# A change to a kernel

A Trainium2 kernel in raw Bass. Each change is traced through the code before it is run; then its result is given, and at the end why.

## The inputs

From the reference program:

~~~python
D_MODEL = 1024
BATCH = 1
SEQ = 256
DEPTH = 2
CHUNK = 64
Q_BLOCK = 128
PLE_DIM = 256
MLA_HEADS = 4
MLA_NOPE = 64
MLA_ROPE = 32
MLA_V = 64
MLA_Q_RANK = 192
MLA_KV_RANK = 128
ROPE_THETA = 10000.0
DIFF_HEADS = 4
DIFF_QK = 64
DIFF_V = 2 * DIFF_QK
SB_HEADS = 4
SB_D = 64
REL_BUCKETS = 32
REL_MAX_DIST = 128
N_EXPERTS = 16
N_GROUPS = 4
EXPERTS_PER_GROUP = N_EXPERTS // N_GROUPS
TOP_K = 2
D_EXPERT = 512
MLA_IN = MLA_Q_RANK + MLA_KV_RANK + MLA_ROPE
DIFF_IN = 2 * DIFF_HEADS * 2 * DIFF_QK + DIFF_HEADS * DIFF_V
SB_IN = 3 * SB_HEADS * SB_D
D_IN = MLA_IN + DIFF_IN + SB_IN
D_MIX = MLA_HEADS * MLA_V + DIFF_HEADS * DIFF_V + SB_HEADS * SB_D
DEEPNORM_ALPHA = (2 * DEPTH) ** 0.25
DEEPNORM_BETA = (8 * DEPTH) ** -0.25
EPS = 1e-5
NEG_INF = -1e30
N_META = 16
GRID_W = 64
BLOCK = 128
FRONT_PAD = BLOCK - N_META
EPS_2 = 1e-6
D_FF = 4 * D_MODEL
A_HEADS = 4
A_DK = 128
A_DV = 128
A_CHUNK = 64
A_CONV = 5
A_QKW = A_HEADS * A_DK
A_VW = A_HEADS * A_DV
B_HEADS = 8
B_KV = 2
def setup_inputs(seed=0):
    out = dict(first_inputs(seed))
    for name, value in second_inputs(seed + 1).items():
        if name != "x":
            out[name + "_2"] = value
    return out
def setup_inputs(seed=0):
    import zlib
    import numpy as np
    out = dict(_drawn_inputs(seed))
    spreads = {}
    factors = {'mla_q_norm': 8.0,
     'mla_kv_norm': 4.355,
     'attn_norm_g_2': 3.746,
     'a_out_norm_g_2': 6.909,
     'b_q_norm_g_2': 8.0,
     'b_k_norm_g_2': 8.0,
     'b_sink_2': 8.0,
     'c_q_norm_g_2': 8.0,
     'c_k_norm_g_2': 8.0}
    for name, (base, spread) in spreads.items():
        noise = np.random.default_rng([zlib.crc32(name.encode()), seed]).standard_normal(out[name].shape)
        drawn = base * np.exp(spread * noise) if base else spread * noise
        out[name] = __import__('jax').numpy.asarray(drawn.astype(out[name].dtype))
    for name, factor in factors.items():
        out[name] = (out[name] * factor).astype(out[name].dtype)
    return out
~~~

## The kernel

This version passes the check below. Parts that the changes do not touch are left out, as marked.

~~~python
import concourse.bass as bass
from concourse import mybir
from contextlib import ExitStack
import numpy as np
import math
F32 = mybir.dt.float32
I32 = mybir.dt.int32
ALU = mybir.AluOpType
ACT = mybir.ActivationFunctionType
AX = mybir.AxisListType
P = 128
DM = 1024
KC = DM // P
S = 256
NT = S // P
DEPTH = 2
CHUNK = 64
PLE = 256
NEG = -1e30
EPS = 1e-5
ALPHA = float((2 * DEPTH) ** 0.25)
MLA_H, MLA_NOPE, MLA_ROPE, MLA_V, MLA_QR, MLA_KVR = 4, 64, 32, 64, 192, 128
MLA_QK = MLA_NOPE + MLA_ROPE
HALF = MLA_ROPE // 2
MLA_IN = MLA_QR + MLA_KVR + MLA_ROPE
DIFF_H, DIFF_QK, DIFF_V = 4, 64, 128
DIFF_W = DIFF_H * 2 * DIFF_QK
SB_H, SB_D = 4, 64
SB_W = SB_H * SB_D
COL_DQ = MLA_IN
COL_DK = COL_DQ + DIFF_W
COL_DV = COL_DK + DIFF_W
COL_SQ = COL_DV + DIFF_H * DIFF_V
COL_SV = COL_SQ + 2 * SB_W
NE, NG, EPG, DE = 16, 4, 4, 512
FC = DE // P
CAP = 64
ROUNDS = S // CAP
JOBS = NE + 1
TWO_PI_PARTS = (6.28125, 0.0019350051879882812, 3.019916050561733e-07)
PI_IN = 3.1415925
T5_EDGES = [(14, -90), (13, -63), (12, -45), (11, -31), (10, -22), (9, -15), (8, -11)] \
    + [(b, -b) for b in range(7, -1, -1)] \
    + [(16 + n, n) for n in range(1, 9)] + [(25, 12), (26, 16), (27, 23), (28, 32), (29, 46), (30, 64), (31, 91)]
NEDGE = len(T5_EDGES)
N_META, GRID_W, LEVELS = 16, 64, 7
NT2 = NT + 1
LT = S + N_META
EPS2 = 1e-6
D_FF = 4 * DM
A_H, A_D, A_CONV = 4, 128, 5
A_W = A_H * A_D
NA = 3 * A_H
B_H, B_KV, B_HD, B_WIN = 8, 2, 64, 128
B_QW, B_KVW = B_H * B_HD, B_KV * B_HD
C_H, C_KV, C_HD = 8, 2, 128
C_QW, C_KVW = C_H * C_HD, C_KV * C_HD
GRP = 4
CONV_IN = LT + A_CONV - 1
BA = 4 * A_H
KVB = BA + 2 * B_KVW
TOKP = NT2 * P
def rows(t):
    return P if t < NT else N_META
def cols(t):
    return slice(t * P, t * P + rows(t))
def const_tables():
    parts, at, n = [], {}, 0
    def add(name, a):
        nonlocal n
        a = np.asarray(a, np.float32)
        if a.ndim == 1:
            a = np.tile(a[None], (P, 1))
        at[name] = (n, a.shape[1])
        parts.append(a)
        n += a.shape[1]
# ... lines 77 to 87 left out
    add("iota_desc", np.tile(NE - np.arange(NE), NT))
# ... lines 89 to 92 left out
        half, blk = r >> lev & 1, r >> (lev + 1)
# ... lines 94 to 115 left out
EDGE_BUCKETS = [b for b, _ in sorted(T5_EDGES, key=lambda x: x[1])]
NSLOT = 6
SLOT_W = 4096
def program(nc, A, out):
    ctx = ExitStack()
    with ctx:
        def sb(name, n, dt=F32):
            return ctx.enter_context(nc.sbuf_tensor(name, [P, n], dt))
        def sem(name):
            return ctx.enter_context(nc.semaphore(name))
        ps = ctx.enter_context(nc.psum_tensor("ps", [P, 8, 512], F32))
        ring = sb("ring", NSLOT * SLOT_W)
        consts = sb("consts", CONST1)
        h_t = sb("h", 3 * DM)
        hT_t = sb("hT", KC * 272)
        y_t = sb("y", NT * DM)
        ln_par = sb("ln_par", 2 * DM)
        bias_t = sb("bias", DIFF_H * 384)
        arena = sb("arena", 14000)
        small = sb("small", 754)
        prm = sb("prm", MLA_QR + MLA_KVR + DIFF_V + 4 * DIFF_QK)
        ones = sb("ones", P)
        small2 = sb("small2", 671)
        def C(name):
            a, n = CAT[name]
            if a < CONST1:
                return consts[:, a:a + n]
            return ln_par[:, a - CONST1:a - CONST1 + n] if a < CONST2 else bias_t[:, a - CONST2:a - CONST2 + n]
        ident = C("ident")
        h = h_t[:, :].rearrange("p (t d) -> p t d", d=DM)
        hT = hT_t[:, 0:KC * S].rearrange("p (k s) -> p k s", s=S)
        y = y_t[:, :].rearrange("p (t d) -> p t d", d=DM)
        ln_g, ln_b = ln_par[:, 0:DM], ln_par[:, DM:2 * DM]
        bias = bias_t[:, :].rearrange("p (h w) -> p h w", h=DIFF_H)
        def slot(n, k):
            w = SLOT_W // k
            return ring[:, n * SLOT_W:(n + 1) * SLOT_W].rearrange("p (k w) -> p k w", w=w)
        def view(a, n, **kw):
            v = arena[:, a:a + n]
            if kw:
                pat = kw.pop("pat")
                v = v.rearrange(pat, **kw)
            return v
# ... lines 159 to 177 left out
        pick = [view(2048 + i * NT * CAP, NT * CAP, pat="p (t s) -> p t s", t=NT) for i in range(2)]
        pick_gate = [view(2304 + i * NT * CAP, NT * CAP, pat="p (t s) -> p t s", t=NT) for i in range(2)]
        pick_gateT = [view(2560 + i * NT * P, NT * P, pat="p (t s) -> p t s", t=NT)[0:CAP] for i in range(2)]
        xT = [view(3072 + i * KC * CAP, KC * CAP, pat="p (k s) -> p k s", k=KC) for i in range(2)]
        sil = view(4096, DE)[0:CAP]
        hid = view(4608, DE)[0:CAP]
        zero_f = view(5376, 256)
        zeros = zero_f.bitcast(mybir.dt.bfloat16)
        hidT = view(5120, FC * CAP, pat="p (f s) -> p f s", f=FC)
        got = view(9472, DM)[0:CAP]
        ple_sig = view(6144, NT * DM, pat="p (t d) -> p t d", d=DM)
        p_tok = view(8192, NT * PLE, pat="p (t d) -> p t d", d=PLE)
# ... lines 190 to 194 left out
        def tiny(n):
            a = free[0]
            free[0] += n
            return small[:, a:a + n]
# ... lines 199 to 205 left out
        mx, nm, sm, rs = tiny(16), tiny(16), tiny(16), tiny(16)
# ... lines 207 to 242 left out
        WORK2 = 2 * SLOT_W
        def work(a, n, **kw):
            v = ring[:, WORK2 + a:WORK2 + a + n]
            if kw:
                v = v.rearrange(kw.pop("pat"), **kw)
            return v
        def heads(v):
            return v.rearrange("p (h d) -> p h d", h=4)
        U_ = [[heads(work((2 * t + d) * 512, 512)) for d in range(2)] for t in range(NT2)]
        QKT = [[heads(work(3072 + (2 * t + d) * 512, 512)) for d in range(2)] for t in range(NT2)]
        AT = [heads(work(6144 + d * 2048, 512)) for d in range(2)]
        T_ = [heads(work(6656 + d * 2048, 512)) for d in range(2)]
        X_ = [heads(work(7168 + d * 2048, 512)) for d in range(2)]
        BT = [heads(work(7680 + d * 2048, 512)) for d in range(2)]
# ... lines 257 to 278 left out
        def tiny2(n):
            a = free2[0]
            free2[0] += n
            return small2[:, a:a + n]
# ... lines 283 to 295 left out
        ROW = 8 + 8 + A_D + 2 * B_HD + 8 + 2 * C_HD
        o_ = [0]
        def row_par(n):
            a = o_[0]
            o_[0] += n
            return prm[:, a:a + n]
# ... lines 302 to 330 left out
        slot_full = [sem(f"slot_full{i}") for i in range(NSLOT)]
# ... lines 332 to 358 left out
        picked_ready, rank_mm, crowd_ready = sem("picked_ready"), sem("rank_mm"), sem("crowd_ready")
        sel_ready, xg_mm, xg_ev, tr_mm, tr_ev = (sem(n) for n in ("sel_ready", "xg_mm", "xg_ev", "tr_mm", "tr_ev"))
        gu_mm, sil_ev, hid_ev, ht_mm, ht_ev = (sem(n) for n in ("gu_mm", "sil_ev", "hid_ev", "ht_mm", "ht_ev"))
        dn_mm, got_ev, sum_done = sem("dn_mm"), sem("got_ev"), sem("sum_done")
        out_done = sem("out_done")
        MOE_TURNS = NE // 2
        FF_TURNS = D_FF // 512 // 2
        AB_GROUPS = [(s, j, None, P) for s in range(3) for j in range(4)] \
            + [(s, None, t, n) for s, n in ((3, A_W), (4, B_QW), (5, KVB)) for t in range(NT2)]
        NAB = len(AB_GROUPS)
        AB_LAST = [max(i for i, g in enumerate(AB_GROUPS) if g[0] == s) + 1 for s in range(6)]
        C_GROUPS = [(4, t, 0) for t in range(NT)] + [(5, t, 512) for t in range(NT)] + [(0, t, C_QW) for t in range(NT2)]
        NCG = len(C_GROUPS)
        UNITS = [(t, d) for t in (2, 0, 1) for d in range(2)]
        LEVEL_STEPS = [(t, lev, d) for t in (2, 0, 1) for lev in range(1, 4 if t == 2 else LEVELS) for d in range(2)]
        SCAN = [(s, d, ((2, 0, 1), (1, 0, 2))[d][s]) for s in range(3) for d in range(2)]
        def last_level(t, lev):
            return lev == (3 if t == 2 else LEVELS - 1)
        ATT = [[(t, g) for t in range(NT2) for g in range(B_KV)], [(t, g) for t in range(NT) for g in range(C_KV)]]
        ATT_BASE = [0, len(ATT[0])]
# ... lines 379 to 385 left out
        FF_BASE = [ff_full, ff_full2]
        FF_TILES = [NT2, NT]
        FF_N = [LT, S]
        block = ctx.enter_context(nc.Block())
        U_GROUPS = [(0, None, t, MLA_IN) for t in range(NT)] \
# ... lines 391 to 393 left out
        NU = len(U_GROUPS)
        U_LAST = [max(i for i, g in enumerate(U_GROUPS) if g[0] == s) + 1 for s in range(6)]
        W_COLS = [(0, MLA_IN), (COL_DQ, DIFF_W), (COL_DK, DIFF_W), (COL_DV, 512), (COL_SQ, 2 * SB_W), (COL_SV, SB_W)]
        def rounds(eng, l, one_round, spare):
            eng.wait_ge(crowd_ready, l + 1)
            crowded = eng.value_load(crowd[0:1, 0:1].bitcast(I32), min_val=0, max_val=1)
            one_round(l * ROUNDS, 0)
            with eng.If(crowded == 1):
                with eng.Fori(1, ROUNDS) as r:
                    one_round(r + l * ROUNDS, r)
            with eng.Else():
                eng.drain()
                for s, n in spare:
                    eng.sem_inc(s, n * (ROUNDS - 1))
        @block.sync
        def _(sp):
            sp.dma_start(consts[:, :], A["consts"][:, 0:CONST1]).then_inc(const_load, 16)
            def wait_last_experts(l, n):
                last = l * ROUNDS * NE + NE - 2 + n // 3
                if n % 3 < 2:
                    sp.wait_ge(gu_mm, last + 1)
                else:
                    sp.wait_ge(dn_mm, 2 * last + 2)
            for l in range(DEPTH):
                for i, (c0, n) in enumerate(W_COLS):
# ... lines 419 to 422 left out
                    if i == 0:
                        o = KC * MLA_IN
                        sp.dma_start(ring[:, o:o + 384], A["mla_w_uq"][l, 0:P, :]).then_inc(slot_full[i], 16)
                        sp.dma_start(ring[0:MLA_QR - P, o + 384:o + 768], A["mla_w_uq"][l, P:MLA_QR, :]).then_inc(slot_full[i], 16)
                        sp.dma_start(ring[:, o + 768:o + 1280], A["mla_w_ukv"][l]).then_inc(slot_full[i], 16)
                for half in range(2):
                    if half == 0:
                        sp.wait_ge(mq_mm, 4 * (l + 1))
                    sp.wait_ge(u_mm, NU * l + U_LAST[half])
                    sp.dma_start(slot(half, KC), A["w_o"][l].rearrange("(k p) n -> p k n", p=P)[:, :, half * 512:half * 512 + 512]).then_inc(slot_full[half], 16)
                for half in range(2):
                    sp.wait_ge(u_mm, NU * l + U_LAST[2 + half])
                    sp.dma_start(slot(2 + half, KC), A["ple_gate"][l].rearrange("(k p) n -> p k n", p=P)[:, :, half * 512:half * 512 + 512]).then_inc(slot_full[2 + half], 16)
                sp.wait_ge(u_mm, NU * l + U_LAST[4])
                sp.dma_start(ring[:, 4 * SLOT_W:4 * SLOT_W + 2 * DM].rearrange("p (k n) -> p k n", n=DM),
# ... lines 438 to 440 left out
                for d in range(2):
                    for j, (name, k) in enumerate((("w_gate", KC), ("w_up", KC), ("w_down", FC))):
                        n = 3 * d + j
                        sp.wait_ge(*first_free[n])
                        sp.dma_start(slot(n, k), A[name][l, d].rearrange("(k p) n -> p k n", p=P)).then_inc(slot_full[n], 16)
                def expert_loads(R, r, first):
                    with sp.Fori(first, MOE_TURNS) as i:
                        for d in range(2):
                            for j, (name, k) in enumerate((("w_gate", KC), ("w_up", KC), ("w_down", FC))):
                                n = 3 * d + j
                                if j < 2:
                                    sp.wait_ge(gu_mm, i * 2 + R * NE + (d - 1))
                                else:
                                    sp.wait_ge(dn_mm, i * 4 + R * (2 * NE) + (2 * d - 2))
                                src = A[name][l].rearrange("e (k p) n -> e p k n", p=P)[bass.ds(i * 2 + d, 1)].rearrange("e p k n -> (e p) k n")
                                sp.dma_start(slot(n, k), src).then_inc(slot_full[n], 16)
                expert_loads(l * ROUNDS, 0, 1)
                sp.wait_ge(crowd_ready, l + 1)
                crowded = sp.value_load(crowd[0:1, 0:1].bitcast(I32), min_val=0, max_val=1)
                with sp.If(crowded == 1):
                    with sp.Fori(1, ROUNDS) as r:
                        expert_loads(r + l * ROUNDS, r, 0)
                    sp.wait_ge(dn_mm, 2 * NE * ROUNDS * (l + 1))
                with sp.Else():
                    for n in range(NSLOT):
                        sp.wait_ge(slot_full[n], fullm(l, n) + 16 * (MOE_TURNS - 1))
                        sp.sem_inc(slot_full[n], 16 * MOE_TURNS * (ROUNDS - 1))
            def cols_of(name, c0, n):
                return A[name].rearrange("(k p) n -> p k n", p=P)[:, :, c0:c0 + n]
            ab_cols = [0, A_W, 2 * A_W, 3 * A_W, 4 * A_W + BA]
            for i, c0 in enumerate(ab_cols):
                wait_last_experts(DEPTH - 1, i)
                sp.dma_start(slot(i, KC), cols_of("w_in_ab", c0, 512)).then_inc(slot_full[i], 16)
            wait_last_experts(DEPTH - 1, 5)
            w5 = ring[:, 5 * SLOT_W:5 * SLOT_W + KC * KVB].rearrange("p (k n) -> p k n", n=KVB)
            sp.dma_start(w5[:, :, 0:BA], cols_of("w_in_ab", 4 * A_W, BA)).then_inc(slot_full[5], 16)
            sp.dma_start(w5[:, :, BA:KVB], cols_of("w_in_ab", 4 * A_W + BA + B_QW, 2 * B_KVW)).then_inc(slot_full[5], 16)
            for half in range(2):
                sp.wait_ge(ab_mm, AB_LAST[half])
                sp.dma_start(slot(half, KC), cols_of("w_out_ab", half * 512, 512)).then_inc(slot_full[half], 16)
            def ff_load(L, j, n, d):
                if n % 2 == 0:
                    src = A["w_ff1"][L].rearrange("(k p) n -> p k n", p=P)[:, :, bass.ds(j * 512, 512)]
                    sp.dma_start(slot(2 * d, KC), src).then_inc(slot_full[2 * d], 16)
                else:
                    src = A["w_ff2"][L].rearrange("(j k p) n -> j p k n", p=P, k=4)[bass.ds(j, 1)].rearrange("j p k n -> (j p) k n")
                    sp.dma_start(slot(2 * d + 1, 4), src).then_inc(slot_full[2 * d + 1], 16)
            for L in range(DEPTH):
                if L == 0:
# ... lines 490 to 492 left out
                    for half in range(2):
                        sp.dma_start(slot(4 + half, KC), cols_of("w_qkv_c", half * 512, 512)).then_inc(slot_full[4 + half], 16)
                    sp.wait_ge(wo_mm, 3)
                    ff_load(L, 0, 0, 0)
                    sp.wait_ge(wo_mm, 6)
                    ff_load(L, 0, 1, 0)
                else:
# ... lines 500 to 503 left out
                    for half in range(2):
                        sp.wait_ge(c_mm, NT * (half + 1))
                        sp.dma_start(slot(4 + half, KC), cols_of("w_out_c", half * 512, 512)).then_inc(slot_full[4 + half], 16)
                    sp.wait_ge(c_mm, NCG)
                    ff_load(L, 0, 0, 0)
# ... lines 509 to 522 left out
        def _(pool):
            pool.memset(eps2, EPS2)
            pool.memset(ones[:, :], 1.0).then_inc(setup_done, 1)
        @block.tensor
        def _(pe):
            def mm(o, lhsT, rhs, a, z):
                return pe.matmul(o, lhsT, rhs, start=a, stop=z)
            def to_feature_major(src, n):
                for g in range(4):
                    t, c0 = g // 2, 4 * (g % 2)
                    for j in range(4):
                        ins = pe.transpose(ps[:, g, j * P:(j + 1) * P], src[:, t, (c0 + j) * P:(c0 + j + 1) * P], ident)
                    ins.then_inc(hT_mm, 1)
                pe.wait_ge(hT_ev, 4 * (n + 1))
# ... lines 537 to 539 left out
            for l in range(DEPTH):
# ... lines 541 to 564 left out
                for t in range(NT):
                    mm(ps[:, t, 0:384], cqT[:, 0, t * P:(t + 1) * P], ring[:, o:o + 384], True, False)
                    mm(ps[:, t, 0:384], cqT[0:MLA_QR - P, 1, t * P:(t + 1) * P], ring[0:MLA_QR - P, o + 384:o + 768], False, True).then_inc(mq_mm, 1)
                for t in range(NT):
                    mm(ps[:, 2 + t, :], ckT[:, t * P:(t + 1) * P], ring[:, o + 768:o + 1280], True, True).then_inc(mq_mm, 1)
                pe.wait_ge(u_ev, NU * (l + 1))
                pe.wait_ge(mla_q, l + 1)
# ... lines 572 to 581 left out
                def probs_times_v(n, t, src, v, dvw, out_bank):
                    for b in range(t + 1):
                        for hd in range(4):
                            ins = pe.transpose(ps[:, 6 + b, hd * P:(hd + 1) * P], src[:, hd, b * P:(b + 1) * P], ident)
                    ins.then_inc(pT_mm, 1)
                    pe.wait_ge(pT_ev, n + 1)
                    for hd in range(4):
                        for b in range(t + 1):
                            ins = mm(ps[:, out_bank, hd * dvw:(hd + 1) * dvw], pT[:, b, hd, :], v(b, hd), b == 0, b == t)
                    ins.then_inc(o_mm, 1)
# ... lines 592 to 681 left out
                def gather(d, G):
                    pe.wait_ge(sel_ready, G)
                    for c in range(KC):
                        for t in range(NT):
                            ins = mm(ps[:, 4, c * CAP:(c + 1) * CAP], h[:, t, c * P:(c + 1) * P], pick[d][:, t, :], t == 0, t == NT - 1)
                    ins.then_inc(xg_mm, 1)
                def transpose_pick(d):
                    for t in range(NT):
                        ins = pe.transpose(ps[0:CAP, 7, t * P:(t + 1) * P], pick_gate[d][:, t, :], ident)
                    ins.then_inc(tr_mm, 1)
                def expert_round(R, r):
                    gather(0, R * JOBS + 1)
                    transpose_pick(0)
                    with pe.Fori(0, MOE_TURNS) as i:
                        for d in range(2):
                            wg, wu, wd = slot(3 * d, KC), slot(3 * d + 1, KC), slot(3 * d + 2, FC)
                            pe.wait_ge(xg_ev, i * 2 + R * JOBS + (d + 1))
                            pe.wait_ge(tr_ev, i * 2 + R * JOBS + (d + 1))
                            for j, w in enumerate((wg, wu)):
                                pe.wait_ge(slot_full[3 * d + j], i * 16 + r * (16 * MOE_TURNS) + fullm(l, 3 * d + j))
                                for k in range(KC):
                                    ins = mm(ps[0:CAP, 6 + j, :], xT[d][:, k, :], w[:, k, :], k == 0, k == KC - 1)
                            ins.then_inc(gu_mm, 1)
                            gather(1 - d, i * 2 + R * JOBS + (d + 2))
                            pe.wait_ge(hid_ev, i * 2 + R * NE + (d + 1))
                            for f in range(FC):
                                ins = mm(ps[:, 6, f * CAP:(f + 1) * CAP], hid[:, f * P:(f + 1) * P], ident[0:CAP, 0:CAP], True, True)
                            ins.then_inc(ht_mm, 1)
                            transpose_pick(1 - d)
                            pe.wait_ge(slot_full[3 * d + 2], i * 16 + r * (16 * MOE_TURNS) + fullm(l, 3 * d + 2))
                            pe.wait_ge(ht_ev, i * 2 + R * NE + (d + 1))
                            for half in (1, 0):
                                if half == 0:
                                    pe.wait_ge(xg_ev, i * 2 + R * JOBS + (d + 2))
                                for f in range(FC):
                                    ins = mm(ps[0:CAP, 4 + half, :], hidT[:, f, :], wd[:, f, half * 512:half * 512 + 512], f == 0, f == FC - 1)
                                ins.then_inc(dn_mm, 1)
                            for half in (1, 0):
                                pe.wait_ge(got_ev, i * 4 + R * (2 * NE) + (2 * d + 2 - half))
                                for t in range(NT):
                                    mm(ps[:, 2 * t + half, :], pick_gateT[d][:, t, :], got[:, half * 512:half * 512 + 512], False, False)
                    pe.wait_ge(tr_ev, R * JOBS + JOBS)
                rounds(pe, l, expert_round, ((xg_mm, JOBS), (tr_mm, JOBS), (gu_mm, NE), (ht_mm, NE), (dn_mm, 2 * NE)))
                for g in range(4):
                    mm(ps[:, g, :], zeros[:, 0:P], zeros[:, 0:512], False, True).then_inc(sum_done, 1)
            def normed_T(n, hn):
                for t in range(NT2):
                    pe.wait_ge(un_ready, NT2 * n + t + 1)
                    for c in range(KC):
                        b, o = (2 * t + c // 4, (c % 4) * P) if t < NT else (4, c * N_META)
                        ins = pe.transpose(ps[:, b, o:o + rows(t)], un[0:rows(t), t, c * P:(c + 1) * P], ident[0:rows(t), 0:rows(t)])
                        if t == NT and c == KC - 1 or t < NT and c % 4 == 3:
                            ins.then_inc(uT_mm, 1)
                pe.wait_ge(uT_ev, 5 * (n + 1))
# ... lines 736 to 751 left out
                def score(i):
                    t, g = steps[i]
                    if i > 0:
                        pe.wait_ge(s2_ready, base + i)
                    for hd in range(GRP):
                        ins = mm(ps[0:tile_rows(t), hd, 0:LT], q(t, g, hd), k(g), True, True)
                    ins.then_inc(s2_mm, 1)
# ... lines 759 to 946 left out
        def _(act):
            chain = [0]
            def link(ins):
                ins.then_inc(act_chain, 1)
                chain[0] += 1
                act.wait_ge(act_chain, chain[0])
            def copy(o, i, scale=1.0):
                return act.activation(o, i, ACT.Copy, scale=scale)
# ... lines 955 to 958 left out
            def load_prm(l):
                o = 0
                for name, n in (("mla_q_norm", MLA_QR), ("mla_kv_norm", MLA_KVR), ("diff_subln", DIFF_V),
                                ("diff_lambda_q1", 64), ("diff_lambda_k1", 64), ("diff_lambda_q2", 64), ("diff_lambda_k2", 64)):
                    act.dma_start(prm[:, o:o + n], A[name][l].partition_broadcast(P)).then_inc(prm_load, 16)
                    o += n
            def load_ln(n):
                l, which = n // 2, n % 2 + 1
                act.dma_start(ln_g, A[f"ln{which}_g"][l].partition_broadcast(P)).then_inc(ln_load, 16)
                act.dma_start(ln_b, A[f"ln{which}_b"][l].partition_broadcast(P)).then_inc(ln_load, 16)
            def feature_major(n):
                for g in range(4):
                    t, c0 = g // 2, 4 * (g % 2)
                    act.wait_ge(hT_mm, 4 * n + g + 1)
                    copy(hT[:, c0:c0 + 4, t * P:(t + 1) * P], ps[:, g, :].rearrange("p (c s) -> p c s", c=4)).then_inc(hT_ev, 1)
            load_prm(0)
            load_ln(0)
# ... lines 976 to 978 left out
            for l in range(DEPTH):
# ... lines 980 to 1009 left out
                def prob_T(n, t):
                    act.wait_ge(pT_mm, n + 1)
                    for b in range(t + 1):
                        ins = copy(pT[:, b, :, :].rearrange("p h q -> p (h q)"), ps[:, 6 + b, :])
                    ins.then_inc(pT_ev, 1)
# ... lines 1015 to 1041 left out
                for t in range(NT):
                    act.wait_ge(sbo_mm, 2 * l + t + 1)
                    copy(y[:, t, DM - SB_W:DM], ps[:, t, 0:SB_W]).then_inc(sbo_ev, 1)
                feature_major(3 * l + 1)
                act.wait_ge(prm_used, l + 1)
# ... lines 1047 to 1061 left out
                    act.activation(ple_sig[:, t, half * 512:half * 512 + 512], ps[:, g, :], ACT.Sigmoid).then_inc(ple_ev, 1)
                def gathered(d, G):
                    act.wait_ge(xg_mm, G)
                    copy(xT[d].rearrange("p k s -> p (k s)"), ps[:, 4, :]).then_inc(xg_ev, 1)
                def expert_round(R, r):
                    gathered(0, R * JOBS + 1)
                    with act.Fori(0, MOE_TURNS) as i:
                        for d in range(2):
                            act.wait_ge(gu_mm, i * 2 + R * NE + (d + 1))
                            act.activation(sil, ps[0:CAP, 6, :], ACT.Silu).then_inc(sil_ev, 1)
                            gathered(1 - d, i * 2 + R * JOBS + (d + 2))
                            act.wait_ge(ht_mm, i * 2 + R * NE + (d + 1))
                            copy(hidT.rearrange("p f s -> p (f s)"), ps[:, 6, 0:FC * CAP]).then_inc(ht_ev, 1)
                            for half in (1, 0):
                                act.wait_ge(dn_mm, i * 4 + R * (2 * NE) + (2 * d + 2 - half))
                                copy(got[:, half * 512:half * 512 + 512], ps[0:CAP, 4 + half, :]).then_inc(got_ev, 1)
                rounds(act, l, expert_round, ((xg_ev, JOBS), (sil_ev, NE), (ht_ev, NE), (got_ev, 2 * NE)))
                if l + 1 < DEPTH:
                    act.wait_ge(ln_used, 2 * l + 2)
                    load_ln(2 * l + 2)
# ... lines 1082 to 1088 left out
            def squares(n):
                for t in range(NT2):
                    link(act.activation(sq_junk, h[:, t, :], ACT.Square, scale=DM ** -0.5, accum_out=ss2[:, t:t + 1]))
                act.activation(tA[:, 0:1], ss2[:, 0:1], ACT.Copy).then_inc(sq_done, 1)
            def to_yT(n, tiles):
                for t in range(tiles):
                    for half in range(2 if t < NT else 1):
                        i = n + 2 * t + half
                        act.wait_ge(yT_mm, i + 1)
                        if t < NT:
                            ins = copy(uT[:, 4 * half:4 * half + 4, cols(t)], ps[:, 2 * t + half, :].rearrange("p (c s) -> p c s", c=4))
                        else:
                            ins = copy(uT[:, :, cols(t)], ps[:, 4, 0:KC * N_META].rearrange("p (c s) -> p c s", c=KC))
                        ins.then_inc(yT_ev, 1)
            def attend(which, probs, pTs, tile_rows):
                steps, base = ATT[which], ATT_BASE[which]
                def exps(i):
                    t, g = steps[i]
                    r = tile_rows(t)
                    act.wait_ge(s2_ready, base + i + 1)
                    if which == 0:
                        act.activation(sk2[0:r, 4 * i:4 * i + 4], sk2[0:r, 4 * i:4 * i + 4], ACT.Exp)
                    for hd in range(GRP):
                        c = 4 * i + hd
                        ins = act.activation(probs[i % 2][0:r, hd, :], probs[i % 2][0:r, hd, :], ACT.Exp,
                                             bias=nm2[0:r, c:c + 1], accum_out=sm2[0:r, c:c + 1])
                    ins.then_inc(s2_exp, 1)
# ... lines 1116 to 1187 left out
            def feed_forward(L):
                n = FF_N[L]
                act.wait_ge(h_ready, (6, 16)[L])
                squares(2 * L + 1)
                with act.Fori(0, FF_TURNS) as i:
                    for d in range(2):
                        act.wait_ge(f1_ev, i * 8 + (32 * L + 4 * d + 4))
                        for f in range(4):
                            act.wait_ge(f1_mm, i * 8 + (32 * L + 4 * d + f + 1))
                            act.activation(rl[d][:, f, 0:n], ps[:, f, 0:n], ACT.Relu).then_inc(f1_relu, 1)
# ... lines 1198 to 1215 left out
        def _(dve):
            chain = [0]
            def link(ins):
                ins.then_inc(dve_chain, 1)
                chain[0] += 1
                dve.wait_ge(dve_chain, chain[0])
            def tt(o, a, b, op):
                return dve.tensor_tensor(o, a, b, op)
            def ts(o, a, s1, s2, op0, op1=ALU.bypass):
                return dve.tensor_scalar(o, a, s1, s2, op0, op1)
            def stt(o, a, s, b, op0, op1, acc=None):
                return dve.scalar_tensor_tensor(o, a, s, b, op0, op1, accum_out=acc)
            def rsqrt(o, x, n):
                a, xh = rs_a[:, 0:n], rs_xh[:, 0:n]
                link(ts(o.bitcast(I32), x.bitcast(I32), 1, None, ALU.logical_shift_right))
                link(ts(o.bitcast(I32), o.bitcast(I32), -1.0, float(0x5F3759DF), ALU.mult, ALU.add))
                link(ts(xh, x, -0.5, None, ALU.mult))
                for _ in range(4):
                    link(tt(a, o, o, ALU.mult))
                    link(tt(a, a, xh, ALU.mult))
                    link(stt(o, a, 1.5, o, ALU.add, ALU.mult))
# ... lines 1237 to 1269 left out
                        ins = stt(bias[:, hd, :], ge[d], delta_t[:, bass.ds(e * 8 + (4 * d + hd), 1)], bias[:, hd, :], ALU.mult, ALU.add)
                    ins.then_inc(edge_step, 1)
                    dve.wait_ge(edge_step, e * 4 + (3 + 2 * d))
            for l in range(DEPTH):
                lam_init = 0.8 - 0.6 * math.exp(-0.3 * l)
                dve.wait_ge(prm_load, 16 * 7 * (l + 1))
                link(ts(g_sub, g_sub, 1.0 - lam_init, None, ALU.mult))
# ... lines 1277 to 1293 left out
                def rotate(o1, o2, x1, x2, cos, sin, tmp):
                    link(tt(tmp, x2, sin, ALU.mult))
                    link(tt(o1, x1, cos, ALU.mult))
                    link(tt(o1, o1, tmp, ALU.subtract))
                    link(tt(tmp, x1, sin, ALU.mult))
                    link(tt(o2, x2, cos, ALU.mult))
                    return tt(o2, o2, tmp, ALU.add)
# ... lines 1301 to 1340 left out
                for t in range(NT):
# ... lines 1342 to 1344 left out
                    for m in range(2):
# ... lines 1346 to 1349 left out
                        link(dve.tensor_reduce(mx[:, c], prob[m][t], AX.X, ALU.max))
                    ts(nm[:, 8 * t:8 * t + 8], mx[:, 8 * t:8 * t + 8], -1.0, None, ALU.mult).then_inc(s_ready, 1)
                for t in range(NT):
                    r = rs[:, 8 * t:8 * t + 8]
# ... lines 1354 to 1376 left out
                dve.wait_ge(z_sum, l + 1)
                tt(zm, zm, ps[:, 4:8, 0:384], ALU.subtract).then_inc(z_arg, 1)
                def layer_norm(n, add):
                    dve.wait_ge(ln_load, 32 * (n + 1))
# ... lines 1381 to 1395 left out
                def mixed(t, half):
                    dve.wait_ge(mix_mm, 4 * l + 2 * half + t + 1)
                    return ps[:, 4 + 2 * half + t, :]
# ... lines 1399 to 1455 left out
                link(dve.tensor_reduce(crowd[:, 1:2], ps[:, 7, NT * NE:NT * NE + NE], AX.X, ALU.max))
                ts(crowd[:, 0:1].bitcast(I32), crowd[:, 1:2], float(CAP), None, ALU.is_gt).then_inc(crowd_ready, 1)
                def select(d, col, r):
                    a, _ = CAT["iota"]
                    iota = consts[:, bass.ds(r * CAP + a, CAP)]
                    for t in range(NT):
                        own = slot_of[:, bass.ds(col + t * JOBS, 1)]
                        ts(pick[d][:, t, :], iota, own, None, ALU.is_equal)
                        ins = ts(pick_gate[d][:, t, :], iota, own, gate_w[:, bass.ds(col + t * JOBS, 1)], ALU.is_equal, ALU.mult)
                    ins.then_inc(sel_ready, 1)
                def transposed(d, G):
                    dve.wait_ge(tr_mm, G)
                    dve.tensor_copy(pick_gateT[d].rearrange("p t s -> p (t s)"), ps[0:CAP, 7, 0:NT * P]).then_inc(tr_ev, 1)
                def expert_round(R, r):
                    select(0, 0, r)
                    transposed(0, R * JOBS + 1)
                    with dve.Fori(0, MOE_TURNS) as i:
                        for d in range(2):
                            select(1 - d, i * 2 + (d + 1), r)
                            dve.wait_ge(sil_ev, i * 2 + R * NE + (d + 1))
                            tt(hid, sil, ps[0:CAP, 7, :], ALU.mult).then_inc(hid_ev, 1)
                            transposed(1 - d, i * 2 + R * JOBS + (d + 2))
                rounds(dve, l, expert_round, ((sel_ready, JOBS), (hid_ev, NE), (tr_ev, JOBS)))
                for g in range(4):
                    dve.wait_ge(sum_done, 4 * l + g + 1)
                    t, half = g // 2, g % 2
# ... lines 1482 to 1501 left out
            def add_tiles(tiles, wait, bank):
                for half in range(2):
                    for t in range(tiles):
                        wait(half, t)
                        c = slice(half * 512, half * 512 + 512)
                        r = rows(t)
                        tt(h[0:r, t, c], h[0:r, t, c], ps[0:r, bank(half, t), :], ALU.add).then_inc(h_ready, 1)
# ... lines 1509 to 1543 left out
            def rsqrt2(o, x, n):
                a, xh = tA[:, 0:n], tB[:, 0:n]
                link(ts(o.bitcast(I32), x.bitcast(I32), 1, None, ALU.logical_shift_right))
                link(ts(o.bitcast(I32), o.bitcast(I32), -1.0, float(0x5F3759DF), ALU.mult, ALU.add))
                link(ts(xh, x, -0.5, None, ALU.mult))
                for _ in range(4):
                    link(tt(a, o, o, ALU.mult))
                    link(tt(a, a, xh, ALU.mult))
                    link(stt(o, a, 1.5, o, ALU.add, ALU.mult))
            def head_norm(o, x, g_, junk, n, d, r, ss, rst):
                shape = [r, n, d]
                link(tt(junk, x, x, ALU.mult))
                link(dve.tensor_reduce(ss[0:r, :], junk, AX.X, ALU.add))
                link(ts(ss, ss, 1.0 / d, EPS2, ALU.mult, ALU.add))
                rsqrt2(rst, ss, n)
                link(tt(x, x, rst[0:r, :].unsqueeze(2).to_broadcast(shape), ALU.mult))
                link(tt(o, x, g_[0:r, :].unsqueeze(1).to_broadcast(shape), ALU.mult))
# ... lines 1561 to 1624 left out
            link(dve.tensor_copy(gcl, ps[:, 0, 0:48]))
            tt(edec, gcl[:, 24:48], gcl[:, 0:24], ALU.subtract).then_inc(gc_copy, 1)
            step = 0
            shape4 = [P, A_H, P]
            incl = [C("tri_le").unsqueeze(1).to_broadcast(shape4), C("tri_ge").unsqueeze(1).to_broadcast(shape4)]
            eye = ident.unsqueeze(1).to_broadcast(shape4)
            def level_mask(lev, d):
                return C(f"level{lev}_{'fwd' if d == 0 else 'bwd'}").unsqueeze(1).to_broadcast(shape4)
# ... lines 1633 to 1667 left out
            for i, (s, d, t) in enumerate(SCAN):
                c = slice(t * 8 + d * 4, t * 8 + d * 4 + 4)
                def bc(x):
                    return x[:, c].unsqueeze(2).to_broadcast(shape4)
                O = heads(oacc[:, t, :])
# ... lines 1673 to 1719 left out
            def add_tiles_back(L):
                for t in range(FF_TILES[L]):
                    for half in range(2):
                        dve.wait_ge(back_mm, 6 * L + 2 * t + half + 1)
                        c = slice(half * 512, half * 512 + 512)
                        r = rows(t)
                        tt(h[0:r, t, c], h[0:r, t, c], ps[0:r, 2 * t + half, :], ALU.add).then_inc(h_ready, 1)
# ... lines 1727 to 1732 left out
            def axial(o, x, t, n, r):
                xe = x.rearrange("p h (d two) -> p h d two", two=2)
                oe = o.rearrange("p h (d two) -> p h d two", two=2)
                c, s = (a[0:r, t, :].unsqueeze(1).to_broadcast([r, n, 64]) for a in (cos_a, sin_a))
                link(rotate(oe[:, :, :, 0], oe[:, :, :, 1], xe[:, :, :, 0], xe[:, :, :, 1], c, s, crt[0:r, 0:n, :]))
# ... lines 1738 to 1753 left out
def full0(l):
    return slot_count(0, l) + 64
def slot_count(n, l):
    per = 16 * (NE // 2) * ROUNDS + 16 + (48 if n == 0 else 0) + (16 if n < 5 else 0)
    return l * per
def full(l, n):
    return slot_count(n, l) + 16
def fullx(l, n):
    return slot_count(n, l) + (64 if n == 0 else 16) + 16
def fullm(l, n):
    return slot_count(n, l) + (64 if n == 0 else 16) + (16 if n < 5 else 0) + 16
_NAMES = ["x", "p", "positions", "w_in", "mla_q_norm", "mla_w_uq", "mla_kv_norm", "mla_w_ukv", "diff_lambda_q1",
          "diff_lambda_k1", "diff_lambda_q2", "diff_lambda_k2", "diff_subln", "rel_bias", "w_o", "ln1_g", "ln1_b",
          "router_w", "router_b", "w_gate", "w_up", "w_down", "ple_proj", "ple_gate", "ln2_g", "ln2_b"]
def kernel(**inputs):
# ... lines 1769 to 1788 left out
    args = {n[3:]: nc.dram_tensor(n, a.shape, mybir.dt.from_np(a.dtype), kind="ExternalInput").ap() for n, a in arrays.items()}
    o = nc.dram_tensor("out", (S, DM), F32, kind="ExternalOutput").ap()
# ... lines 1791 to 1794 left out
~~~

## The check

Each version is built for the chip and then run in the instruction-level simulator with its race detector on. The run must end, and the outputs must be finite and agree with the reference within bounds. A version can fail by a data race, a semaphore race, a deadlock, NaN or inf, wrong values, a read of memory that it has not written, or a refusal by the build. The simulator fills memory that was never written with NaN and refuses most reads of bytes that still belong to an earlier tile. The race detector takes semaphore waits and drains, with what follows from them, as order. Queue order serves between TensorE's matmuls and transposes, except in the row-tile case below; on another engine it does not order a compute instruction's write after an earlier compute instruction's read, whatever the distance. It also counts as data races, when nothing orders them, two engines on one PSUM bank and 32-partition quadrant, reads included; two matmuls from different row tiles of one tiling mode into one bank and quadrant; and two Pool instructions in which different Q7 cores both read or both write the same 16 partitions, the cores being counted from each operand's start partition. A wait on an engine's compute instruction covers its earlier compute instructions. Most reads of SBUF or PSUM bytes last written under another tensor's name are refused, padding included.

## Change 1, to the kernel above

~~~diff
--- before.py
+++ after.py
@@ -4,6 +4,7 @@
 import numpy as np
 import math
 F32 = mybir.dt.float32
+F32R = mybir.dt.float32r
 I32 = mybir.dt.int32
 ALU = mybir.AluOpType
 ACT = mybir.ActivationFunctionType
@@ -37,6 +38,9 @@
 CAP = 64
 ROUNDS = S // CAP
 JOBS = NE + 1
+UNIT = 1024
+UNITS_E = 12
+HI_BUFS = 4
 TWO_PI_PARTS = (6.28125, 0.0019350051879882812, 3.019916050561733e-07)
 PI_IN = 3.1415925
 T5_EDGES = [(14, -90), (13, -63), (12, -45), (11, -31), (10, -22), (9, -15), (8, -11)] \
@@ -123,15 +127,18 @@
             return ctx.enter_context(nc.sbuf_tensor(name, [P, n], dt))
         def sem(name):
             return ctx.enter_context(nc.semaphore(name))
+        def sb_pair(name, n):
+            at = (nc.sbuf_base + 31) // 32 * 32
+            return sb(name, n), nc.alloc_sbuf_tensor_at(name + "_r", [P, n], F32R, offset=at)
         ps = ctx.enter_context(nc.psum_tensor("ps", [P, 8, 512], F32))
-        ring = sb("ring", NSLOT * SLOT_W)
+        ring, ring_r = sb_pair("ring", NSLOT * SLOT_W)
         consts = sb("consts", CONST1)
         h_t = sb("h", 3 * DM)
-        hT_t = sb("hT", KC * 272)
-        y_t = sb("y", NT * DM)
+        hT_t, hT_r = sb_pair("hT", KC * 272)
+        y_t, y_r = sb_pair("y", NT * DM)
         ln_par = sb("ln_par", 2 * DM)
         bias_t = sb("bias", DIFF_H * 384)
-        arena = sb("arena", 14000)
+        arena, arena_r = sb_pair("arena", 14000)
         small = sb("small", 754)
         prm = sb("prm", MLA_QR + MLA_KVR + DIFF_V + 4 * DIFF_QK)
         ones = sb("ones", P)
@@ -150,8 +157,8 @@
         def slot(n, k):
             w = SLOT_W // k
             return ring[:, n * SLOT_W:(n + 1) * SLOT_W].rearrange("p (k w) -> p k w", w=w)
-        def view(a, n, **kw):
-            v = arena[:, a:a + n]
+        def view(a, n, of=arena, **kw):
+            v = of[:, a:a + n]
             if kw:
                 pat = kw.pop("pat")
                 v = v.rearrange(pat, **kw)
@@ -178,12 +185,24 @@
         pick = [view(2048 + i * NT * CAP, NT * CAP, pat="p (t s) -> p t s", t=NT) for i in range(2)]
         pick_gate = [view(2304 + i * NT * CAP, NT * CAP, pat="p (t s) -> p t s", t=NT) for i in range(2)]
         pick_gateT = [view(2560 + i * NT * P, NT * P, pat="p (t s) -> p t s", t=NT)[0:CAP] for i in range(2)]
-        xT = [view(3072 + i * KC * CAP, KC * CAP, pat="p (k s) -> p k s", k=KC) for i in range(2)]
+        XW = KC * CAP
+        xT_hi, xT_lo = ([view(a + i * XW, XW, of=arena_r, pat="p (k s) -> p k s", k=KC) for i in range(2)] for a in (3072, 11840))
+        xT_hi_f = [view(3072 + i * XW, XW, of=arena_r).bitcast(F32) for i in range(2)]
         sil = view(4096, DE)[0:CAP]
         hid = view(4608, DE)[0:CAP]
         zero_f = view(5376, 256)
         zeros = zero_f.bitcast(mybir.dt.bfloat16)
-        hidT = view(5120, FC * CAP, pat="p (f s) -> p f s", f=FC)
+        hidT_hi, hidT_lo = (view(a, FC * CAP, of=arena_r, pat="p (f s) -> p f s", f=FC) for a in (5120, 5632))
+        hidT_hi_f = view(5120, FC * CAP, of=arena_r).bitcast(F32)
+        w_hi = [(hT_r, y_r)[i // 2][:, (i % 2) * UNIT:(i % 2 + 1) * UNIT].rearrange("p (k n) -> p k n", k=2) for i in range(HI_BUFS)]
+        w_hi_f = [v.bitcast(F32) for v in w_hi]
+        def unit(of, d, q):
+            n = 3 * d + q // 4
+            v = of[:, n * SLOT_W:(n + 1) * SLOT_W]
+            if q < 8:
+                return v.rearrange("p (k n) -> p k n", k=KC)[:, 2 * (q % 4):2 * (q % 4) + 2, :]
+            half, f = 1 - (q - 8) // 2, 2 * (q % 2)
+            return v.rearrange("p (k n) -> p k n", k=FC)[:, f:f + 2, half * 512:half * 512 + 512]
         got = view(9472, DM)[0:CAP]
         ple_sig = view(6144, NT * DM, pat="p (t d) -> p t d", d=DM)
         p_tok = view(8192, NT * PLE, pat="p (t d) -> p t d", d=PLE)
@@ -359,6 +378,7 @@
         picked_ready, rank_mm, crowd_ready = sem("picked_ready"), sem("rank_mm"), sem("crowd_ready")
         sel_ready, xg_mm, xg_ev, tr_mm, tr_ev = (sem(n) for n in ("sel_ready", "xg_mm", "xg_ev", "tr_mm", "tr_ev"))
         gu_mm, sil_ev, hid_ev, ht_mm, ht_ev = (sem(n) for n in ("gu_mm", "sil_ev", "hid_ev", "ht_mm", "ht_ev"))
+        xg_hi, ht_hi, hi_ready, lo_ready, unit_used = (sem(n) for n in ("xg_hi", "ht_hi", "hi_ready", "lo_ready", "unit_used"))
         dn_mm, got_ev, sum_done = sem("dn_mm"), sem("got_ev"), sem("sum_done")
         out_done = sem("out_done")
         MOE_TURNS = NE // 2
@@ -689,18 +709,26 @@
                     for t in range(NT):
                         ins = pe.transpose(ps[0:CAP, 7, t * P:(t + 1) * P], pick_gate[d][:, t, :], ident)
                     ins.then_inc(tr_mm, 1)
+                def split_products(o, x_hi, x_lo, d, q, k0, n, i, R):
+                    pe.wait_ge(lo_ready, i * (2 * UNITS_E) + R * (NE * UNITS_E) + (d * UNITS_E + q + 1))
+                    hi, lo = w_hi[q % HI_BUFS], unit(ring_r, d, q)
+                    for j in range(2):
+                        k = k0 + j
+                        mm(o, x_hi[:, k, :], hi[:, j, :], k == 0, False)
+                        last = mm(o, x_lo[:, k, :], hi[:, j, :], False, False)
+                        if j == 1:
+                            last.then_inc(unit_used, 1)
+                        ins = mm(o, x_hi[:, k, :], lo[:, j, :], False, k == n - 1)
+                    return ins
                 def expert_round(R, r):
                     gather(0, R * JOBS + 1)
                     transpose_pick(0)
                     with pe.Fori(0, MOE_TURNS) as i:
                         for d in range(2):
-                            wg, wu, wd = slot(3 * d, KC), slot(3 * d + 1, KC), slot(3 * d + 2, FC)
                             pe.wait_ge(xg_ev, i * 2 + R * JOBS + (d + 1))
                             pe.wait_ge(tr_ev, i * 2 + R * JOBS + (d + 1))
-                            for j, w in enumerate((wg, wu)):
-                                pe.wait_ge(slot_full[3 * d + j], i * 16 + r * (16 * MOE_TURNS) + fullm(l, 3 * d + j))
-                                for k in range(KC):
-                                    ins = mm(ps[0:CAP, 6 + j, :], xT[d][:, k, :], w[:, k, :], k == 0, k == KC - 1)
+                            for q in range(8):
+                                ins = split_products(ps[0:CAP, 6 + q // 4, :], xT_hi[d], xT_lo[d], d, q, 2 * (q % 4), KC, i, R)
                             ins.then_inc(gu_mm, 1)
                             gather(1 - d, i * 2 + R * JOBS + (d + 2))
                             pe.wait_ge(hid_ev, i * 2 + R * NE + (d + 1))
@@ -708,20 +736,19 @@
                                 ins = mm(ps[:, 6, f * CAP:(f + 1) * CAP], hid[:, f * P:(f + 1) * P], ident[0:CAP, 0:CAP], True, True)
                             ins.then_inc(ht_mm, 1)
                             transpose_pick(1 - d)
-                            pe.wait_ge(slot_full[3 * d + 2], i * 16 + r * (16 * MOE_TURNS) + fullm(l, 3 * d + 2))
                             pe.wait_ge(ht_ev, i * 2 + R * NE + (d + 1))
-                            for half in (1, 0):
-                                if half == 0:
+                            for q in range(8, UNITS_E):
+                                if q == 10:
                                     pe.wait_ge(xg_ev, i * 2 + R * JOBS + (d + 2))
-                                for f in range(FC):
-                                    ins = mm(ps[0:CAP, 4 + half, :], hidT[:, f, :], wd[:, f, half * 512:half * 512 + 512], f == 0, f == FC - 1)
-                                ins.then_inc(dn_mm, 1)
+                                ins = split_products(ps[0:CAP, 5 - (q - 8) // 2, :], hidT_hi, hidT_lo, d, q, 2 * (q % 2), FC, i, R)
+                                if q % 2 == 1:
+                                    ins.then_inc(dn_mm, 1)
                             for half in (1, 0):
                                 pe.wait_ge(got_ev, i * 4 + R * (2 * NE) + (2 * d + 2 - half))
                                 for t in range(NT):
                                     mm(ps[:, 2 * t + half, :], pick_gateT[d][:, t, :], got[:, half * 512:half * 512 + 512], False, False)
                     pe.wait_ge(tr_ev, R * JOBS + JOBS)
-                rounds(pe, l, expert_round, ((xg_mm, JOBS), (tr_mm, JOBS), (gu_mm, NE), (ht_mm, NE), (dn_mm, 2 * NE)))
+                rounds(pe, l, expert_round, ((xg_mm, JOBS), (tr_mm, JOBS), (gu_mm, NE), (ht_mm, NE), (dn_mm, 2 * NE), (unit_used, NE * UNITS_E)))
                 for g in range(4):
                     mm(ps[:, g, :], zeros[:, 0:P], zeros[:, 0:512], False, True).then_inc(sum_done, 1)
             def normed_T(n, hn):
@@ -1062,20 +1089,29 @@
                     act.activation(ple_sig[:, t, half * 512:half * 512 + 512], ps[:, g, :], ACT.Sigmoid).then_inc(ple_ev, 1)
                 def gathered(d, G):
                     act.wait_ge(xg_mm, G)
-                    copy(xT[d].rearrange("p k s -> p (k s)"), ps[:, 4, :]).then_inc(xg_ev, 1)
+                    copy(xT_hi[d].rearrange("p k s -> p (k s)"), ps[:, 4, :]).then_inc(xg_hi, 1)
                 def expert_round(R, r):
                     gathered(0, R * JOBS + 1)
                     with act.Fori(0, MOE_TURNS) as i:
                         for d in range(2):
+                            def high_part(q):
+                                if q % 4 == 0:
+                                    n = 3 * d + q // 4
+                                    act.wait_ge(slot_full[n], i * 16 + r * (16 * MOE_TURNS) + fullm(l, n))
+                                act.wait_ge(unit_used, i * (2 * UNITS_E) + R * (NE * UNITS_E) + (d * UNITS_E + q + 1))
+                                copy(w_hi[q % HI_BUFS], unit(ring, d, q)).then_inc(hi_ready, 1)
+                            for q in range(UNITS_E - 1):
+                                high_part(q)
                             act.wait_ge(gu_mm, i * 2 + R * NE + (d + 1))
                             act.activation(sil, ps[0:CAP, 6, :], ACT.Silu).then_inc(sil_ev, 1)
+                            high_part(UNITS_E - 1)
                             gathered(1 - d, i * 2 + R * JOBS + (d + 2))
                             act.wait_ge(ht_mm, i * 2 + R * NE + (d + 1))
-                            copy(hidT.rearrange("p f s -> p (f s)"), ps[:, 6, 0:FC * CAP]).then_inc(ht_ev, 1)
+                            copy(hidT_hi.rearrange("p f s -> p (f s)"), ps[:, 6, 0:FC * CAP]).then_inc(ht_hi, 1)
                             for half in (1, 0):
                                 act.wait_ge(dn_mm, i * 4 + R * (2 * NE) + (2 * d + 2 - half))
                                 copy(got[:, half * 512:half * 512 + 512], ps[0:CAP, 4 + half, :]).then_inc(got_ev, 1)
-                rounds(act, l, expert_round, ((xg_ev, JOBS), (sil_ev, NE), (ht_ev, NE), (got_ev, 2 * NE)))
+                rounds(act, l, expert_round, ((xg_hi, JOBS), (sil_ev, NE), (ht_hi, NE), (got_ev, 2 * NE), (hi_ready, NE * UNITS_E)))
                 if l + 1 < DEPTH:
                     act.wait_ge(ln_used, 2 * l + 2)
                     load_ln(2 * l + 2)
@@ -1270,6 +1306,7 @@
                         ins = stt(bias[:, hd, :], ge[d], delta_t[:, bass.ds(e * 8 + (4 * d + hd), 1)], bias[:, hd, :], ALU.mult, ALU.add)
                     ins.then_inc(edge_step, 1)
                     dve.wait_ge(edge_step, e * 4 + (3 + 2 * d))
+            dve.memset(mx[:, 0:1], 0.0).then_inc(unit_used, HI_BUFS)
             for l in range(DEPTH):
                 lam_init = 0.8 - 0.6 * math.exp(-0.3 * l)
                 dve.wait_ge(prm_load, 16 * 7 * (l + 1))
@@ -1466,16 +1503,30 @@
                 def transposed(d, G):
                     dve.wait_ge(tr_mm, G)
                     dve.tensor_copy(pick_gateT[d].rearrange("p t s -> p (t s)"), ps[0:CAP, 7, 0:NT * P]).then_inc(tr_ev, 1)
+                def gathered_rest(d, G):
+                    dve.wait_ge(xg_hi, G)
+                    tt(xT_lo[d].rearrange("p k s -> p (k s)"), ps[:, 4, :], xT_hi_f[d], ALU.subtract).then_inc(xg_ev, 1)
                 def expert_round(R, r):
                     select(0, 0, r)
                     transposed(0, R * JOBS + 1)
+                    gathered_rest(0, R * JOBS + 1)
                     with dve.Fori(0, MOE_TURNS) as i:
                         for d in range(2):
-                            select(1 - d, i * 2 + (d + 1), r)
+                            def low_part(q):
+                                dve.wait_ge(hi_ready, i * (2 * UNITS_E) + R * (NE * UNITS_E) + (d * UNITS_E + q + 1))
+                                tt(unit(ring_r, d, q), unit(ring, d, q), w_hi_f[q % HI_BUFS], ALU.subtract).then_inc(lo_ready, 1)
+                            for q in range(UNITS_E - 1):
+                                if q == 4:
+                                    select(1 - d, i * 2 + (d + 1), r)
+                                low_part(q)
                             dve.wait_ge(sil_ev, i * 2 + R * NE + (d + 1))
                             tt(hid, sil, ps[0:CAP, 7, :], ALU.mult).then_inc(hid_ev, 1)
+                            low_part(UNITS_E - 1)
+                            gathered_rest(1 - d, i * 2 + R * JOBS + (d + 2))
+                            dve.wait_ge(ht_hi, i * 2 + R * NE + (d + 1))
+                            tt(hidT_lo.rearrange("p f s -> p (f s)"), ps[:, 6, 0:FC * CAP], hidT_hi_f, ALU.subtract).then_inc(ht_ev, 1)
                             transposed(1 - d, i * 2 + R * JOBS + (d + 2))
-                rounds(dve, l, expert_round, ((sel_ready, JOBS), (hid_ev, NE), (tr_ev, JOBS)))
+                rounds(dve, l, expert_round, ((sel_ready, JOBS), (hid_ev, NE), (tr_ev, JOBS), (xg_ev, JOBS), (ht_ev, NE), (lo_ready, NE * UNITS_E)))
                 for g in range(4):
                     dve.wait_ge(sum_done, 4 * l + g + 1)
                     t, half = g // 2, g % 2
~~~

### Trace

1. Hunks in diff order.
 - Constants: `F32R`, `UNIT = 1024`, `UNITS_E = 12`, `HI_BUFS = 4`.
 - `sb_pair`: float32r aliases `ring_r`, `hT_r`, `y_r`, `arena_r` over existing tensors. `view` takes `of`.
 - Views: `xT_hi` at arena 3072, `xT_lo` at 11840, `hidT_hi` at 5120, `hidT_lo` at 5632, four `w_hi` buffers over hT and y, and `unit`.
 - Five semaphores: `xg_hi`, `ht_hi`, `hi_ready`, `lo_ready`, `unit_used`.
 - PE: `split_products` replaces the gate, up and down products (banks 6, 7, 5, 4) and drops the `slot_full` waits. `unit_used` joins the spare list.
 - ACT: 12 `high_part` copies per expert. The banks 4 and 6 copies now raise `xg_hi` and `ht_hi`.
 - DVE: `memset(mx[:, 0:1])` raises `unit_used` by 4. `low_part`, `gathered_rest` and a `hidT_lo` subtraction are added, `select` and `transposed` move, and the spare list grows.

2. Columns. XW = 8*64 = 512. `xT_hi` covers 3072..4096 and `sil` starts at 4096. `xT_lo` covers 11840..12864, inside 14000. `hidT_hi` is 5120..5376, `zero_f` 5376..5632, `hidT_lo` 5632..5888, and `ple_sig` starts at 6144. `got` is 9472..10496. No printed view overlaps. Lines 159 to 177 and 190 to 194, which may name a tenant at 5632 or 11840, are left out. `w_hi[0..1]` take hT columns 0..2048 of 2176, and `w_hi[2..3]` take y columns 0..2048 of 2048. The aliases allocate at the same offset, so space grows by nothing visible.

3. Unit geometry. Does `unit` match the contraction index? q=0: slot 3d, rows k 0..1. q=5: slot 3d+1, k 2..3, `k0 = 2*(5%4) = 2`. q=7: k 6..7, stop at k=7. q=8: slot 3d+2, half 1, f 0..1, bank 5-0 = 5. q=9: f 2..3, stop at 3. q=10: half 0, bank 4. q=11: f 2..3, bank 4. `k == 0` gives start once per group, on the first of three products. The sum is hi*hi + lo*hi + hi*lo, so only lo*lo is lost. The output is 64 partitions by 512 floats, one bank.

4. Name ownership. DMA fills `ring`; ACT reads `unit(ring, d, q)`. DVE reads `unit(ring, d, q)` and writes `unit(ring_r, d, q)` over the same bytes, element on element. PE reads `ring_r` only after `lo_ready`. Could anyone read that unit as `ring` after the write? ACT's read precedes `hi_ready`, which DVE waited for, and no other reader appears before the next DMA. `w_hi_f` and `xT_hi_f` are bitcasts of the `_r` tensors that ACT wrote, so the name stays the same. hT is rewritten by `feature_major` under its own name before the next layer uses it. y's next printed write is the `sbo` copy; its other writes lie in left-out lines.

5. Initial credit. The memset gives `unit_used` 4. ACT's wait for unit q of expert 0 is q+1: q=0..3 pass with 1..4, and q=4 wants 5, one used unit, which is the last reader of `w_hi[0]`. The increment sits on the second product of j=1, the last read of `hi`; the Trainium skill's page "TensorE: Matmul & The Clock Gate" says matmuls complete in program order, so earlier reads are covered. DVE's own read of `w_hi_f` is behind `lo_ready`, which PE waited on. Middle trip i=4, d=1, q=6, R=0: wait 96+12+7 = 115, so 111 used, which is unit index 110; the unit being produced is index 114, four later, same buffer. Last: i=7, d=1, q=11: wait 192, 188 used.

6. Is an increment of 4 on a compute instruction legal? The overview page of the Trainium skill says compute semaphores increment by 1, while the builder's description shows `then_inc` taking an amount and `sem_inc` takes large ones here. No printed line rejects 4. This stays a modest doubt. The memset destination is `mx`, which the next printed writer, `link(dve.tensor_reduce(mx[:, c], ...))`, reaches only after `link(ts(g_sub, ...))`; that wait covers the memset.

7. Deadlock. PE finishes units 0..7 and raises `gu_mm`. ACT runs ahead: q=10 needs 7 used, met by unit 6. ACT then waits `gu_mm`, does Silu, and q=11 needs 8 used, met by unit 7. DVE does low 0..10, with `select(1-d)` at q=4, so PE's `gather` after unit 7 has its `sel_ready`. DVE multiplies after `sil_ev`, does low 11 after ACT's q=11, then `gathered_rest` after `xg_hi`. PE waits `hid_ev`, transposes hid, and `ht_mm` frees ACT's `hidT_hi`; `ht_hi` frees DVE; `ht_ev` frees PE. `transpose_pick` is issued before that wait, so `transposed` ends. PE's q=10 needs `xg_ev`, raised earlier by DVE. ACT then waits `dn_mm`. Next expert: q=0 needs 9 used, while all 12 are used by then. The cycle closes nowhere. Round entry: DVE does `select`, `transposed`, `gathered_rest`, against PE's `gather(0)` and `transpose_pick(0)`: consistent.

8. PSUM sharing. Bank 4: ACT copies, then DVE reads after `xg_hi`; PE's down half 0 waits `xg_ev`, now DVE's, which implies both. The next gather into bank 4 follows `got_ev` for half 0. Bank 6: ACT reads, DVE reads after `ht_hi`, PE rewrites it only after `ht_ev`. The ht products overwrite gate sums after `hid_ev`, behind Silu. Bank 7: DVE's multiply precedes `hid_ev`, and `transposed` precedes the `tr_ev` that PE waits for before units 0..7. ACT on 4 against DVE on 4: ACT's next access needs `dn_mm` for half 0, after `xg_ev`. No pair is left open.

9. SBUF reuse. `xT_hi[1-d]` and `xT_lo[1-d]` are rewritten after `xg_mm` of a gather that PE issues behind the previous expert's products. `hidT_hi` and `hidT_lo` wait `ht_mm`, behind the previous down products; DVE's read of `hidT_hi_f` reached PE through `ht_ev`. `pick[1-d]`: `select` now runs later than before; DVE has already waited for the `tr_mm` that PE raises behind its last reader, `gather`. `pick_gateT[1-d]`: `tr_mm` follows the previous scatter. First writes to hT and y by ACT come after `gathered(0)` waited `xg_mm`, behind PE's earlier reads of hT and y.

10. Removed waits. PE lost three `slot_full` waits. ACT waits `slot_full[n]` at q = 0, 4, 8 with the same sums, and `hi_ready` then `lo_ready` carry this to DVE and PE. SP reloads gate and up behind `gu_mm`, down behind `dn_mm`; each of those implies that ACT and DVE finished with that slot. `wait_last_experts` uses the same pair. The final products of a group are the last to read `lo`, and they carry or precede the signal.

11. Spare increments. Per round: `unit_used` 16*12 = 192 by PE, `hi_ready` 192 by ACT, `lo_ready` 192 by DVE, `xg_hi` and `xg_ev` 17, `ht_hi` and `ht_ev` 16. The lists match the raising engines. Uncrowded layer 0 leaves `unit_used` at 4+192+576 = 772; layer 1's q=0 waits 768+1 = 769 and q=4 waits 773. Right. Could DVE's extra on `xg_ev` or `lo_ready` meet PE's last waits (17, 192)? DVE adds it after a drain that follows its own 17th and 192nd increments, so the needed value always stands first. PE's `unit_used` extra follows ACT's last wait, since PE unit 11 needed `hi_ready`. Crowded: R=1 waits 193 against 4+192. Right.

12. Operands. Both matmul operands are float32r, written under float32r by ACT or DVE. DVE's subtractions have at most one PSUM input, and the SBUF pair starts at partition 0. No Pool access is added.

13. Weighing. The riskiest new access is the in-place write of `unit(ring_r, d, q)` over DMA-filled weights. It closes by `dve.wait_ge(hi_ready, ...)` before it and by the `lo_ready` wait before PE. What remains is a left-out tenant of arena 11840..12864 or 5632..5888, a later read of y under its old name, the increment of 4, and how exactly float32r rounds. None is shown failing by a printed line, so the forecast is a pass.

Verdict before the run: it passes the check (chance of passing: 76 in 100).

### Result

The version passed the check.

## Why change 1 passed

A near version read memory that it had not written, or went out of bounds:

~~~text
RuntimeError: Attempt to read data for sbuf tensor arena (id: 16) accessed memory that's potentially conflicting with
  - arena_r_52 (line 132, 
~~~

From that version to this one:

~~~diff
--- before.py
+++ after.py
@@ -188,5 +188,5 @@
         XW = KC * CAP
         xT_hi, xT_lo = ([view(a + i * XW, XW, of=arena_r, pat="p (k s) -> p k s", k=KC) for i in range(2)] for a in (3072, 11840))
-        xT_hi_f = [view(3072 + i * XW, XW) for i in range(2)]
+        xT_hi_f = [view(3072 + i * XW, XW, of=arena_r).bitcast(F32) for i in range(2)]
         sil = view(4096, DE)[0:CAP]
         hid = view(4608, DE)[0:CAP]
@@ -194,7 +194,7 @@
         zeros = zero_f.bitcast(mybir.dt.bfloat16)
         hidT_hi, hidT_lo = (view(a, FC * CAP, of=arena_r, pat="p (f s) -> p f s", f=FC) for a in (5120, 5632))
-        hidT_hi_f = view(5120, FC * CAP)
+        hidT_hi_f = view(5120, FC * CAP, of=arena_r).bitcast(F32)
         w_hi = [(hT_r, y_r)[i // 2][:, (i % 2) * UNIT:(i % 2 + 1) * UNIT].rearrange("p (k n) -> p k n", k=2) for i in range(HI_BUFS)]
-        w_hi_f = [(hT_t, y_t)[i // 2][:, (i % 2) * UNIT:(i % 2 + 1) * UNIT].rearrange("p (k n) -> p k n", k=2) for i in range(HI_BUFS)]
+        w_hi_f = [v.bitcast(F32) for v in w_hi]
         def unit(of, d, q):
             n = 3 * d + q // 4
~~~

The change gives `arena`, `hT` and `y` a second name over the same bytes, and ACT writes the high parts under the float32r name. DVE must read them back as F32 to form the remainders. The easiest break is that readback. It holds because `xT_hi_f`, `hidT_hi_f` and `w_hi_f` are `.bitcast(F32)` of the `_r` views, so writer and reader share one tensor name.

The near version took `view(3072 + i * XW, XW)`, `view(5120, FC * CAP)` and slices of `hT_t` and `y_t`: same offsets, other names. Its message, a read for tensor `arena` conflicting with `arena_r`, fits those lines. The reader is likely `gathered_rest`, whose `xT_hi_f` follows ACT's write of `xT_hi`, since it runs first; the message names no instruction. The rule is the stated check: most reads of bytes last written under another tensor's name are refused.

The weights obey it too. DMA writes `ring`, ACT and DVE read `unit(ring, d, q)`, and only then does DVE write `unit(ring_r, d, q)`, which PE reads after `lo_ready`. `unit_used` starts at 4, so unit q+4 reuses a `w_hi` buffer only after unit q's last `hi` product.

On a chip. No chip run of this version is shown, and a pass in the simulator leaves that open.

The trace in hindsight. The forecast was right. Step 4 decided it: it asks who wrote the bytes under which name and closes with the bitcasts of the `_r` tensors, though it names `w_hi_f` and `xT_hi_f` and leaves `hidT_hi_f` out. Step 5 closes the buffer reuse: 115 awaited with 4 given means 111 units used, index 110, for unit 114. Step 11's 772 against 769 and 773 also recounts. The result settles, for this check, step 6's increment of 4, the rounding of float32r, the arena columns at 5632 and 11840, and the later use of `y`. Steps 2, 4 and 9 rested partly on left-out lines for those columns and for `y`.

To carry over. When a change lays a second tensor of another dtype over existing SBUF bytes, list for each read the name under which those bytes were last written, and check that a reinterpreted read is a bitcast of that same tensor.
